# A change to a kernel

A Trainium2 kernel in raw Bass. Each change is traced through the code before it is run; then its result is given, and at the end why.

## The inputs

From the reference program:

~~~python
D_MODEL = 1024
BATCH = 1
SEQ = 512
DEPTH = 2
DEC_BATCH = 8
DEC_SEQ = 1
PAST_LEN = 256
PAGE_SIZE = 128
N_A = DEPTH // 2
N_B = DEPTH - N_A
HEAD_DIM = 64
N_HEADS = D_MODEL // (2 * HEAD_DIM)
QK_DIM = N_HEADS * 2 * HEAD_DIM
V_DIM = N_HEADS * 2 * HEAD_DIM
D_FF = ((8 * D_MODEL // 3 + 255) // 256) * 256
CONV_WIDTH = 31
ROPE_THETA = 10000.0
Q_BLOCK = 128
EPS = 1e-6
LAMBDA_STD = 0.1
kernel_name = "yoco_conformer_diffattn_step"
_drawn_inputs = setup_inputs
def setup_inputs(seed: int = 0) -> dict:
    key = jax.random.key(seed)
    ks = jax.random.split(key, 32)
    n_pages = PAST_LEN // PAGE_SIZE
    n_pool = (DEC_BATCH * n_pages * 5) // 4
    f32 = jnp.float32
    nrm = lambda k, shape, s: jax.random.normal(k, shape, f32) * s
    gain = lambda k, shape: 1.0 + 0.02 * jax.random.normal(k, shape, f32)
    page_table = jax.random.permutation(ks[5], n_pool)[:DEC_BATCH * n_pages]
    page_table = page_table.reshape(DEC_BATCH, n_pages).astype(jnp.int32)
    return {
        "x_prompt": nrm(ks[0], (BATCH, SEQ, D_MODEL), 1.0),
        "x_sample": nrm(ks[1], (DEC_BATCH, DEC_SEQ, D_MODEL), 1.0),
        "state_conv": nrm(ks[2], (N_A, DEC_BATCH, CONV_WIDTH - 1, D_MODEL), 0.5),
        "cache_k": nrm(ks[3], (n_pool, PAGE_SIZE, N_HEADS, 2 * HEAD_DIM), 1.0),
        "cache_v": nrm(ks[4], (n_pool, PAGE_SIZE, N_HEADS, 2 * HEAD_DIM), 1.0),
        "page_table": page_table,
        "norm_ffn": gain(ks[6], (DEPTH, 2, D_MODEL)),
        "ffn_w_in": nrm(ks[7], (DEPTH, 2, D_MODEL, 2 * D_FF), D_MODEL ** -0.5),
        "ffn_w_out": nrm(ks[8], (DEPTH, 2, D_FF, D_MODEL), D_FF ** -0.5),
        "norm_mix": gain(ks[9], (DEPTH, D_MODEL)),
        "conv_w_in": nrm(ks[10], (N_A, D_MODEL, 2 * D_MODEL), D_MODEL ** -0.5),
        "conv_b_in": nrm(ks[11], (N_A, 2 * D_MODEL), 0.02),
        "conv_dw": nrm(ks[12], (N_A, CONV_WIDTH, D_MODEL), CONV_WIDTH ** -0.5),
        "conv_dw_b": nrm(ks[13], (N_A, D_MODEL), 0.02),
        "conv_ln_g": gain(ks[14], (N_A, D_MODEL)),
        "conv_ln_b": nrm(ks[15], (N_A, D_MODEL), 0.02),
        "conv_w_out": nrm(ks[16], (N_A, D_MODEL, D_MODEL), D_MODEL ** -0.5),
        "conv_b_out": nrm(ks[17], (N_A, D_MODEL), 0.02),
        "kv_norm": gain(ks[18], (D_MODEL,)),
        "w_kv": nrm(ks[19], (D_MODEL, QK_DIM + V_DIM), D_MODEL ** -0.5),
        "w_q": nrm(ks[20], (N_B, D_MODEL, QK_DIM), D_MODEL ** -0.5),
        "lambda_q1": nrm(ks[21], (N_B, HEAD_DIM), LAMBDA_STD),
        "lambda_k1": nrm(ks[22], (N_B, HEAD_DIM), LAMBDA_STD),
        "lambda_q2": nrm(ks[23], (N_B, HEAD_DIM), LAMBDA_STD),
        "lambda_k2": nrm(ks[24], (N_B, HEAD_DIM), LAMBDA_STD),
        "subln_g": gain(ks[25], (N_B, 2 * HEAD_DIM)),
        "w_o": nrm(ks[26], (N_B, V_DIM, D_MODEL), V_DIM ** -0.5),
        "norm_final": gain(ks[27], (D_MODEL,)),
    }
def setup_inputs(seed=0):
    import zlib
    import numpy as np
    out = dict(_drawn_inputs(seed))
    spreads = {}
    factors = {'norm_ffn': 3.76,
     'norm_mix': 2.667,
     'conv_b_in': 2.754,
     'conv_ln_g': 3.259,
     'conv_ln_b': 2.867,
     'kv_norm': 2.906,
     'lambda_q1': 4.077,
     'lambda_k1': 6.874,
     'subln_g': 41.346,
     'norm_final': 9.702,
     'conv_b_out': 5.392}
    for name, (base, spread) in spreads.items():
        noise = np.random.default_rng([zlib.crc32(name.encode()), seed]).standard_normal(out[name].shape)
        drawn = base * np.exp(spread * noise) if base else spread * noise
        out[name] = __import__('jax').numpy.asarray(drawn.astype(out[name].dtype))
    for name, factor in factors.items():
        out[name] = (out[name] * factor).astype(out[name].dtype)
    return out
~~~

## The kernel

This version passes the check below. Parts that the changes do not touch are left out, as marked.

~~~python
import math
from contextlib import ExitStack
import numpy as np
import concourse.bass as bass
from concourse import mybir
from concourse.alu_op_type import AluOpType as ALU
F32 = mybir.dt.float32
F32R = mybir.dt.float32r
BF16 = mybir.dt.bfloat16
I32 = mybir.dt.int32
ACT = mybir.ActivationFunctionType
AX = mybir.AxisListType
P = 128
D = 1024
KD = D // P
SEQ = 512
NS = 8
T = SEQ + NS
HALF = T // 2
FF = 2816
KF = FF // P
HEADS = 8
HD = 64
CW = 31
# ... lines 25 to 31 left out
KW = KF // 2
MIX = KF - KD
NEG = -1.0e30
VEC = {}
_at = 0
for _name, _n in (("ffn", 4 * KD), ("mix", 2 * KD), ("kv", KD), ("final", KD), ("b_in", 2 * KD),
                  ("dw", CW * KD), ("dw_b", KD), ("ln_g", KD), ("ln_b", KD), ("b_out", KD), ("sub", 1)):
    VEC[_name] = _at
    _at += _n
# ... lines 41 to 47 stand in the diff
        self.kind, self.tiles, self.chunks, self.per, self.weights, self.j = kind, tiles, chunks, per, weights, j
        self.groups = chunks // 4
        self.chunk0 = self.unit0 = self.pair0 = self.h0 = self.set = self.next = None
def plan(w_in, w_out, c_in, c_out, w_kv, w_q, w_o):
    def pair(w, half):
# ... lines 53 to 60 left out
    def ffn(j):
        return [Phase("up", KD, 2 * KF, 1, pair(w_in[j // 2, j % 2], 0), j),
                Phase("down", KW, 2 * KD, 2, down(w_out[j // 2, j % 2]), j)]
    phases = (ffn(0) + [Phase("conv_in", KD, 2 * KD, 1, pair(c_in[0], 1)), Phase("conv_out", KD, KD, 1, square(c_out[0]))]
# ... lines 65 to 67 left out
    for ph in phases:
        ph.chunk0, ph.unit0, ph.pair0, ph.h0 = chunk, unit, pairs, h
        chunk += ph.chunks
        unit += ph.chunks // ph.per
        pairs += ph.chunks // 2 if ph.kind in ("up", "conv_in") else 0
        h += {"up": KF, "conv_in": KD}.get(ph.kind, 0)
        if ph.kind in ("up", "conv_in", "k", "q"):
            ph.set = sets
            sets += 1
        elif ph.kind == "v":
            ph.set = sets - 1
    for a, b in zip(phases, phases[1:]):
        a.next = b
    return phases
def trunk(nc, xT, vec_d, cst_d, rope_d, lam_d, stateT, state, cache_k, cache_v, pages, w_in, w_out, c_in, c_out,
          w_kv, w_q, w_o, y_d, conv_d, new_state_d, k_d, v_d, vs_d):
    q_dram = nc.dram_tensor("q_dram", (NS, D), F32, kind="Internal").ap()
    phases = plan(w_in, w_out, c_in, c_out, w_kv, w_q, w_o)
    KIND = {}
    for ph in phases:
        KIND.setdefault(ph.kind, []).append(ph)
    last_phase = phases[-1]
    with ExitStack() as ctx:
        def sb(name, shape, dt=F32):
            return ctx.enter_context(nc.sbuf_tensor(name, shape, dt))
        def sem(name):
            return ctx.enter_context(nc.semaphore(name))
        cursor = [-(-nc.sbuf_base // 32) * 32]
        top = cursor[0]
        def place(name, shape, dt=F32, at=None):
            size = int(np.prod(shape[1:])) * (2 if dt == BF16 else 4)
            if at is None:
                at = cursor[0]
                cursor[0] += -(-size // 32) * 32
            where[name] = (at, at + -(-size // 32) * 32)
            return nc.alloc_sbuf_tensor_at(name, shape, dt, offset=at)
        where = {}
        xg_hi = place("xg_hi", [P, KD, T], F32R)
        xg_lo = place("xg_lo", [P, KD, T], F32R)
        h_hi = place("h_hi", [P, KF, T], F32R)
        h_lo = place("h_lo", [P, KF, T], F32R)
        x = place("x", [P, KD, T])
        raw = place("raw", [P, 4, KW * P])
        w_hi = place("w_hi", [P, 2, KW * P], F32R)
        w_lo = place("w_lo", [P, 2, KW * P], F32R)
        rstd = place("rstd", [P, T])
        acc = place("acc", [P, T])
        sq = place("sq", [P, 2, T])
        t_gate = place("t_gate", [P, 2, T])
        t_act = place("t_act", [P, 2, T])
        t_out = place("t_out", [P, 2, T])
        vec = place("vec", [P, NVEC])
        cst = place("cst", [P, NCST])
        ones_d = place("ones_d", [P, P])
        ident_b = place("ident_b", [P, P], BF16)
        mask_b = place("mask_b", [P, P], BF16)
        v_s = place("v_s", [P, HEADS, NS])
        neglam = place("neglam", [P, 1])
        pairco = place("pairco", [P, 1])
        sub_g = place("sub_g", [P, 1])
        lam_s = place("lam_s", [1, 8])
        pages_s = place("pages_s", [1, NS * NPG], I32)
        mx = place("mx", [P, 2, 2])
        nmx = place("nmx", [P, 2, 2])
        lsum = place("lsum", [P, 2, 2])
        rl = place("rl", [P, 2, 2])
        rl2 = place("rl2", [P, 2])
        mx_s = place("mx_s", [P, 4])
# ... lines 136 to 141 stand in the diff
        room = MIX * T * 4
        def over(base, size, items):
            made, at = [], base
            for name, shape in items:
                made.append(place(name, shape, at=at))
                at = where[name][1]
# ... lines 148 to 157 stand in the diff
        kT, at_n, aT, s_dec, p_dec, an_dec = over(HH, room, [
            ("kT", [P, KD, T]), ("at_n", [P, 2, SEQ]), ("aT", [P, 2, SEQ]), ("s_dec", [P, NPG, NS, 2 * HEADS]),
            ("p_dec", [P, PAST + 1]), ("an_dec", [P, NS, HEADS])])
        vT, page = over(XG, 2 * KD * T * 4, [("vT", [P, SEQ // P, D]), ("page", [P, 4, D])])
        page_4, = over(where["cs_q"][0], 2 * T * 4, [("page_4", [P, D])])
        tg0 = where["t_gate"][0]
        qb, kprod = over(tg0, 6 * T * 4, [("qb", [P, 2, D]), ("kprod", [P, D])])
        av, = over(XG, SEQ // P * D * 4, [("av", [HD, D])])
        at_dec, own, dec_o, dec_sq, dec_n, z_dec = over(tg0 + D * 4, 2 * D * 4, [("at_dec", [P, NPG, NS, HD + HEADS])] + [
# ... lines 167 to 198 left out
        in_state = sem("in_state")
# ... lines 200 to 206 left out
        rope_done = sem("rope_done")
        v_turned = sem("v_turned")
        v_copied = sem("v_copied")
        vs_copied = sem("vs_copied")
# ... lines 211 to 217 stand in the diff
        conv_done = sem("conv_done")
        centred = sem("centred")
        ln_scaled = sem("ln_scaled")
        ln_done = sem("ln_done")
# ... lines 222 to 243 left out
        kred_done = sem("kred_done")
        d_new, d_scores, d_max, d_exp, d_weights = (sem(n) for n in ("d_new", "d_scores", "d_max", "d_exp", "d_weights"))
        d_turned, d_turned_read, d_out, d_squared, d_stat, d_normed = (
            sem(n) for n in ("d_turned", "d_turned_read", "d_out", "d_squared", "d_stat", "d_normed"))
# ... lines 248 to 254 stand in the diff
        N_OUT = 16 * (KD + 2)
        block = ctx.enter_context(nc.Block())
        def groups(engine, ph, body, first=False, last=False):
            a, b = int(first), ph.groups - int(last)
            if ph.groups <= 2:
                a = b = ph.groups
                for g in range(a):
                    body(g)
                return
            if first:
                body(0)
            with engine.Fori(a, b) as g:
                body(g)
            if last:
                body(ph.groups - 1)
        def wait_then_address(engine, semaphore, value):
            engine.wait_ge(semaphore, value)
            if not isinstance(value, int):
                engine.wait_ge(inputs, N_IN)
        def coming(ph, g, c):
            if c < 2:
                return ph, g, c + 2
            if isinstance(g, int) and g == ph.groups - 1:
                return (ph.next, 0, c - 2) if ph.next else None
            return ph, g + 1, c - 2
        def col(name, i):
            at = VEC[name] + i
            return vec[:, at:at + 1] if isinstance(at, int) else vec[:, bass.ds(at, 1)]
        def at(tensor, m):
            return tensor[:, m, :] if isinstance(m, int) else tensor[:, bass.ds(m, 1), :].rearrange("p a t -> p (a t)")
        def gain(s, k):
            name, i = (("ffn", 0), ("mix", 0), ("ffn", 1), ("kv", 0), ("ffn", 2), ("mix", 1), ("ffn", 3))[s]
            return col(name, KD * i + k)
# ... lines 288 to 298 left out
        def shares(m):
            return LAST_TAPS if isinstance(m, int) and m == KD - 1 else (DVE_TAPS, PE_TAPS)
        def diagonal(m, i):
            return diag[:, (m + i // PE_TAPS) % 2 if isinstance(m, int) else m, i % PE_TAPS, :]
        def fresh(ph):
            return ph.kind in ("up", "conv_in", "k", "q") and not (ph.kind == "up" and ph.j == 2)
        @block.sync
        def _(sp):
            def load_chunk(ph, g, c):
                n = ph.chunk0 + 4 * g + c
                if not (isinstance(n, int) and n < 4):
                    wait_then_address(sp, weights_ready, n - 3)
                dst = raw[:, c, 0:ph.tiles * P].rearrange("p (k c) -> p k c", c=P)
                sp.dma_start(dst, ph.weights(g, c)).then_inc(raw_full[c], 16)
            def page_of(i, cache):
                pg = sp.value_load(pages_s[0:1, i:i + 1], min_val=0, max_val=NPOOL - 1)
                return cache[bass.ds(pg, 1), :, :].rearrange("a t f -> (a t) f")
            def load_page(i):
                if i >= len(K_SLOTS):
                    sp.wait_ge(kprod_done, i - len(K_SLOTS) + 1)
                s = i % len(K_SLOTS)
                sp.dma_start(K_SLOTS[s], page_of(i, cache_k)).then_inc(k_page_full[s], 16)
            def load_q(b):
                if b >= 2:
                    sp.wait_ge(kprod_done, NPG * (b - 1))
                sp.dma_start(qb[:, b % 2, :], q_dram[b:b + 1, :].broadcast_to([P, D])).then_inc(qb_full[b % 2], 16)
            def load_v_page(i):
                if i == 0:
                    sp.wait_ge(kprod_done, NS * NPG)
                if i >= len(V_SLOTS):
                    sp.wait_ge(v_page_used, i - len(V_SLOTS) + 1)
                s = i % len(V_SLOTS)
                sp.dma_start(V_SLOTS[s], page_of(i, cache_v)).then_inc(v_page_full[s], 16)
            first_chunk = phases[0]
            sp.dma_start(vec[:, :], vec_d).then_inc(vec_in, 16)
            load_chunk(first_chunk, 0, 0)
            for i in range(len(x_in)):
                k = slice(i * KD // len(x_in), (i + 1) * KD // len(x_in))
                sp.dma_start(x[:, k, :], xT[:, k, :]).then_inc(x_in[i], 16)
            load_chunk(first_chunk, 0, 1)
            sp.dma_start(cst[:, :], cst_d).then_inc(inputs, 16)
            sp.dma_start(lam_row[0:1, :, :], lam_d).then_inc(inputs, 16)
# ... lines 341 to 346 stand in the diff
                        load_chunk(ph, 0, c)
                    sp.wait_ge(chunk_used, ph.chunk0)
                    sp.wait_ge(rope_done, 2 * KD)
                    for i in range(NS * NPG):
                        load_page(i)
                        if i == 1:
                            sp.wait_ge(q_stored, 16)
# ... lines 354 to 359 left out
                elif ph.kind == "conv_in":
                    for g in range(ph.groups):
                        for c in range(4):
                            load_chunk(ph, g, c)
                else:
                    groups(sp, ph, lambda g: [load_chunk(ph, g, c) for c in range(4)
                                              if not (ph is first_chunk and isinstance(g, int))], first=ph is first_chunk)
            sp.wait_ge(kv_out, N_KV_OUT)
            sp.wait_ge(out_done, N_OUT)
        @block.tensor
        def _(pe):
            def chunk(ph, g, c, between=(), tiles=None, halves=(0, 1)):
# ... lines 372 to 376 left out
                if part == 0 and not (isinstance(u, int) and u < 2):
                    pe.wait_ge(drained, u - 1)
                opening = isinstance(g, int) and g == 0 and c < ph.per and ph.kind != "v"
                for k in tiles or range(ph.tiles):
# ... lines 381 to 383 left out
                    if ph.kind == "down":
                        hi, lo, need = h_hi[:, kk], h_lo[:, kk], (h_ready, ph.h0 - KF + kk + 1)
                    elif ph.kind == "conv_out":
                        hi, lo, need = h_hi[:, MIX + kk], h_lo[:, MIX + kk], (h_ready, ph.h0 - KD + kk + 1)
                    elif ph.kind == "o":
# ... lines 389 to 405 left out
            def tap_products(m):
# ... lines 407 to 410 left out
                for i in range(n):
                    if i % PE_TAPS == 0:
                        pe.wait_ge(diag_made, PE_TAPS * m + min(i + PE_TAPS, n))
# ... lines 414 to 419 left out
            def layer_norm(made):
# ... lines 421 to 425 left out
                for m in range(KD):
                    pe.wait_ge(squared, 2 * KD + m + 1)
                    mean(m, sq[:, m % 2, :], ps_stat).then_inc(sq_used, 1)
# ... lines 429 to 593 left out
            for ph in phases:
                if fresh(ph):
                    sums += KD
                def body(g):
                    for c in range(4):
                        opening = isinstance(g, int) and g == 0
                        if ph is phases[0] and opening and c == 1:
                            chunk(ph, g, c, {3: lambda: variance(sums, None)})
                            spread(made + 1)
                        elif ph.kind == "o" and opening and c < 2:
                            chunk(ph, g, c, halves=(1,))
                        else:
                            chunk(ph, g, c, {2: lambda: spread(made + 1)} if opening and c == 1 and fresh(ph) else ())
                        r = 4 * g + c - 1
                        if opening and c == 0:
                            if fresh(ph) and ph is not phases[0]:
                                variance(sums, (rstd_made, made) if made else None)
                        elif ph.kind == "k":
                            rotate(r, K0 + r)
                        elif ph.kind == "q":
                            rotate(KD + r, Q0 + r)
                        elif ph.kind == "v" and r >= 0:
                            turn_v(r)
                        if ph.kind == "conv_in" and c % 2:
                            m = 2 * g + c // 2
                            if m >= 1:
                                tap_products(m - 1)
                            if m >= 3:
                                conv_mean(m - 3)
# ... lines 623 to 645 left out
        def _(act):
            def round_hi(ph, g, c):
# ... lines 648 to 652 left out
                nc.scalar.activation(w_hi[:, c % 2, 0:w], raw[:, c, 0:w], ACT.Copy).then_inc(hi_made, 1)
            def ahead(ph, g, c):
                to = coming(ph, g, c)
                if to:
                    round_hi(*to)
            def x_hi(s, m):
                nc.scalar.activation(xg_hi[:, m, :], x[:, m, :], ACT.Copy, scale=gain(s, m)).then_inc(xg_hi_made, 1)
# ... lines 660 to 667 left out
            for m in range(1, KD):
                if m >= 3:
                    act.wait_ge(summed, m - 1)
                nc.scalar.activation(sq[:, m % 2, :], x[:, m, :], ACT.Square).then_inc(squared, 1)
            act.wait_ge(inputs, N_IN)
            nc.scalar.activation(ident_b[:, :], cst[:, C_ID:C_ID + P], ACT.Copy).then_inc(mask_made, 1)
            nc.scalar.activation(mask_b[:, :], cst[:, C_MASK:C_MASK + P], ACT.Copy).then_inc(mask_made, 1)
            act.wait_ge(lam_step, 2)
            nc.scalar.activation(lam_s[0:1, 2:4], lam_s[0:1, 0:2], ACT.Exp).then_inc(lam_step, 1)
            act.dma_start(new_state_d, state[:, 1:CW - 1, :]).then_inc(out_done, 16)
            def up(ph):
                def body(g):
                    for q in range(2):
                        u, p = ph.unit0 + 4 * g + 2 * q, ph.pair0 + 2 * g + q
                        ahead(ph, g, 2 * q)
                        act.wait_ge(drained, u + 1)
                        nc.scalar.activation(t_act[:, q, :], t_gate[:, q, :], ACT.Silu).then_inc(act_done, 1)
                        ahead(ph, g, 2 * q + 1)
                        wait_then_address(act, drained, u + 2)
                        if isinstance(g, int) and g == 0 and q == 0 and ph.j in (1, 2):
                            if ph.j == 1:
                                act.wait_ge(out_done, 16 * 2)
                            else:
                                act.wait_ge(kv_out, N_KV_OUT)
                        nc.scalar.activation(at(h_hi, 2 * g + q), t_out[:, q, :], ACT.Copy).then_inc(h_hi_made, 1)
                groups(act, ph, body, first=True, last=True)
            def residual(ph):
                key = (ph.kind, ph.j)
                sums = SUMS_BEFORE[key]
                def body(g):
                    for c in range(4):
                        ahead(ph, g, c)
                        if c % ph.per == ph.per - 1:
                            m = (4 * g + c) if ph.per == 1 else 2 * g + c // 2
                            act.wait_ge(summed, sums + m - 1)
                            wait_then_address(act, drained, ph.unit0 + m + 1)
                            if SET_AFTER[key] is not None:
                                nc.scalar.activation(at(xg_hi, m), at(x, m), ACT.Copy, scale=gain(SET_AFTER[key], m)
                                                     ).then_inc(xg_hi_made, 1)
                            slot = (c if ph.per == 1 else c // 2) % 2
                            nc.scalar.activation(sq[:, slot, :], at(x, m), ACT.Square).then_inc(squared, 1)
                groups(act, ph, body, last=True)
            def conv_in(ph):
                def sigmoid(g, q):
                    wait_then_address(act, drained, ph.unit0 + 4 * g + 2 * q + 1)
                    nc.scalar.activation(t_act[:, q, :], t_gate[:, q, :], ACT.Sigmoid, bias=col("b_in", KD + 2 * g + q)
                                         ).then_inc(act_done, 1)
                def diagonals(m, slot, first, count):
                    v, _ = shares(m)
                    for i in range(first, first + count):
                        nc.scalar.activation(diagonal(slot, i), cst[:, C_ID:C_ID + P], ACT.Copy,
                                             scale=col("dw", KD * (v + i) + m)).then_inc(diag_made, 1)
                def body(g):
                    for q in range(2):
                        m = 2 * g + q
# ... lines 723 to 731 stand in the diff
                            ahead(ph, following[0], 2 * following[1] + 1)
                            if not (isinstance(m, int) and m == 0):
                                wait_then_address(act, pe_tapped, m)
                            diagonals(m + 1, 1 - q, 0, PE_TAPS)
                        else:
                            act.wait_ge(pe_tapped, m)
                            diagonals(m, q, PE_TAPS, shares(m)[1] - PE_TAPS)
# ... lines 739 to 741 left out
                diagonals(0, 0, 0, PE_TAPS)
                groups(act, ph, body, first=True, last=True)
                act.wait_ge(summed, 2 * KD)
                for m in range(KD):
# ... lines 746 to 748 left out
                    nc.scalar.activation(sq[:, m % 2, :], conv[:, m, :], ACT.Square).then_inc(squared, 1)
                act.dma_start(conv_d, tail[:, :, :]).then_inc(out_done, 16)
                for m in range(KD):
                    act.wait_ge(ln_scaled, m + 1)
                    nc.scalar.activation(t_act[:, m % 2, :], t_gate[:, m % 2, :], ACT.Silu, scale=col("ln_g", m),
                                         bias=col("ln_b", m)).then_inc(ln_done, 1)
                    act.wait_ge(ln_done, m + 1)
                    nc.scalar.activation(h_hi[:, MIX + m, :], t_act[:, m % 2, :], ACT.Copy).then_inc(h_hi_made, 1)
            def rotary(ph):
                for g in range(ph.groups):
# ... lines 759 to 768 left out
            def store_v(m):
                act.wait_ge(v_turned, m + 1)
                nc.scalar.activation(v_tok[:, m, :], ps_all[:, 6, :], ACT.Copy).then_inc(v_copied, 1)
# ... lines 772 to 786 left out
            def attention():
# ... lines 788 to 803 left out
                for s in range(STEPS + 5):
# ... lines 805 to 821 left out
                    if t == 0 and 0 <= h < HEADS:
                        act.wait_ge(o_done, h + 1)
                        nc.scalar.activation(acc[:, 0:SEQ], ps_all[:, 6, :], ACT.Copy)
                        nc.scalar.activation(sq[:, 0, 0:SEQ], ps_all[:, 6, :], ACT.Square).then_inc(o_squared, 1)
                act.wait_ge(v_page_used, NS * NPG)
                nc.scalar.activation(av[:, SEQ:D], ps_all[0:HD, 3, :], ACT.Copy).then_inc(d_av_copied, 1)
# ... lines 828 to 830 left out
                nc.scalar.activation(h_hi[:, MIX:KF, SEQ:T], dec_n[:, :].rearrange("p (h b) -> p h b", h=HEADS),
                                     ACT.Copy, scale=sub_g[:, 0:1]).then_inc(o_hi_made, 1)
# ... lines 833 to 849 left out
        def _(dve):
# ... lines 851 to 862 left out
            def ahead(ph, g, c):
                to = coming(ph, g, c)
# ... lines 865 to 870 left out
            def rms(squares=ps_var):
                made[0] += 1
                dve.wait_ge(var_done, made[0])
                nc.vector.tensor_scalar(var[:, :], squares, EPS, None, ALU.add).then_inc(var_read, 1)
# ... lines 875 to 877 left out
            def scaled(out, slot):
                return nc.vector.tensor_tensor(halves(out), unit[slot], halves(rstd[:, :]), ALU.mult)
            dve.wait_ge(vec_in, 16)
            split_lo(phases[0], 0, 0)
            for m in range(KD):
                x_lo(0, m)
            split_lo(phases[0], 0, 1)
            for m in range(1, KD):
# ... lines 886 to 888 left out
                nc.vector.tensor_tensor(acc[:, :], acc[:, :], sq[:, m % 2, :], ALU.add).then_inc(summed, 2 if m == 1 else 1)
            dve.wait_ge(inputs, N_IN)
            nc.vector.tensor_tensor(lam_prod[0:1, :, :], lam_row[0:1, 0:4:2, :], lam_row[0:1, 1:4:2, :], ALU.mult
                                    ).then_inc(lam_step, 1)
            dve.wait_ge(lam_step, 1)
            nc.vector.tensor_reduce(lam_s[0:1, 0:2], lam_prod[0:1, :, :], AX.X, ALU.add).then_inc(lam_step, 1)
# ... lines 895 to 897 left out
            nc.vector.tensor_scalar(sub_g[:, :], col("sub", 0), 1.0 - LAM_INIT, None, ALU.mult)
            def spread_lambda():
                dve.wait_ge(lam_step, 5)
                link(nc.vector.tensor_scalar(neglam[:, :], ps_all[:, 6, 0:1], float(D), None, ALU.mult))
                nc.vector.scalar_tensor_tensor(pairco[:, :], cst[:, C_ODD:C_ODD + 1], neglam[:, :], cst[:, C_EVEN:C_EVEN + 1],
                                               ALU.mult, ALU.add)
            def up(ph):
                def body(g):
                    for q in range(2):
                        n, p = ph.chunk0 + 4 * g + 2 * q, ph.pair0 + 2 * g + q
                        dve.wait_ge(chunk_used, n + 1)
                        scaled(t_gate[:, q, :], 0).then_inc(drained, 1)
                        ahead(ph, g, 2 * q)
                        dve.wait_ge(chunk_used, n + 2)
                        dve.wait_ge(act_scaled, p + 1 - KD * (ph.j > 0))
# ... lines 913 to 919 stand in the diff
                    for c in range(4):
                        last = c % ph.per == ph.per - 1
                        m = (4 * g + c) if ph.per == 1 else 2 * g + c // 2
                        slot = (c if ph.per == 1 else c // 2) % 2
                        dve.wait_ge(chunk_used, ph.chunk0 + 4 * g + c + 1)
                        if last:
                            op, by = {"down": (ALU.mult, 0.5), "o": (ALU.mult, 1.0)}.get(ph.kind) or (ALU.add, col("b_out", m))
                            xm = halves(at(x, m))
                            nc.vector.scalar_tensor_tensor(xm, unit[slot], by, xm, op, ALU.add).then_inc(drained, 1)
                        ahead(ph, g, c)
                        if last and s is not None:
                            x_lo(s, m)
                groups(dve, ph, body, last=True)
            def taps(m, q, between):
                chains = (conv[:, m, 0:SEQ] if isinstance(m, int) else conv[:, bass.ds(m, 1), 0:SEQ].rearrange("p a t -> p (a t)"),
                          conv_b[:, :])
                for j in range(shares(m)[0]):
                    if j == MID_DVE:
                        between()
                    src = glu[:, q, j:j + SEQ]
                    w = col("dw", KD * j + m)
                    out = chains[j % 2]
                    if j == 0:
                        i = nc.vector.tensor_scalar(out, src, w, col("dw_b", m), ALU.mult, ALU.add)
                    elif j == 1:
                        i = nc.vector.tensor_scalar(out, src, w, None, ALU.mult)
                    else:
                        dve.wait_ge(tapped, DVE_TAPS * m + j - 1)
                        i = nc.vector.scalar_tensor_tensor(out, src, w, out, ALU.mult, ALU.add)
                    i.then_inc(tapped, 1)
                return chains
            def finish(m, q):
                a = conv[:, m, 0:SEQ] if isinstance(m, int) else conv[:, bass.ds(m, 1), 0:SEQ].rearrange("p a t -> p (a t)")
                dve.wait_ge(pe_tapped, m + 1)
                nc.vector.tensor_tensor(a, a, ps_all[:, 4 + q, :], ALU.add).then_inc(conv_done, 1)
            def conv_in(ph):
                nc.vector.memset(glu[:, :, 0:CW - 1], 0.0).then_inc(glu_pad, 1)
                dve.wait_ge(glu_pad, 1)
                def gate(g, q):
                    dve.wait_ge(chunk_used, ph.chunk0 + 4 * g + 2 * q + 1)
                    scaled(t_gate[:, q, :], 0).then_inc(drained, 1)
                    ahead(ph, g, 2 * q)
                def body(g):
                    for q in range(2):
                        n, m, p = ph.chunk0 + 4 * g + 2 * q, 2 * g + q, ph.pair0 + 2 * g + q
                        following = None if isinstance(m, int) and m == KD - 1 else (g + q, 1 - q)
                        dve.wait_ge(chunk_used, n + 2)
                        scaled(t_out[:, q, :], 1).then_inc(drained, 1)
                        dve.wait_ge(drained, ph.unit0 + 4 * g + 2 * q + 2)
                        dve.wait_ge(act_done, p + 1)
                        nc.vector.scalar_tensor_tensor(glu[:, q, CW - 1:CW - 1 + T], t_out[:, q, :], col("b_in", m), t_act[:, q, :],
                                                       ALU.add, ALU.mult).then_inc(glu_done, 1)
# ... lines 972 to 993 stand in the diff
                dve.wait_ge(mean_done, 1)
                for m in range(KD):
                    cm = halves(conv[:, m, :])
                    nc.vector.tensor_tensor(cm, cm, ps_rot, ALU.subtract).then_inc(centred, 1)
# ... lines 998 to 1004 left out
                for m in range(KD):
                    nc.vector.tensor_tensor(t_gate[:, m % 2, :], conv[:, m, :], rstd[:, :], ALU.mult).then_inc(ln_scaled, 1)
# ... lines 1007 to 1009 left out
            def rotary(ph):
                r0 = 0 if ph.kind == "k" else KD
                cs = cs_k if ph.kind == "k" else cs_q
                def sine(r):
                    dve.wait_ge(rot_done, r + 1)
                    nc.vector.tensor_tensor(halves(t_out[:, r % 2, :]), ps_rot, halves(cs[:, 1, :]), ALU.mult
                                            ).then_inc(sin_done, 1)
                for g in range(ph.groups):
# ... lines 1018 to 1029 left out
            def v(ph):
                for g in range(ph.groups):
# ... lines 1032 to 1045 left out
            def attention():
                def maxima(s):
# ... lines 1048 to 1050 left out
                    nc.vector.tensor_scalar(nmx[:, s % 2, :], mx[:, s % 2, :], -SCALE, None, ALU.mult).then_inc(max_done, 1)
                def combine(s):
# ... lines 1053 to 1059 left out
                    nc.vector.scalar_tensor_tensor(at_n[:, e, 0:keys], pr[:, e, 0, 0:keys], rl[:, e, 0:1], pr[:, e, 1, 0:keys],
                                                   ALU.mult, ALU.add).then_inc(a_done, 1)
                def own_scores():
                    nc.vector.memset(z_dec[:, :, :, :], 0.0).then_inc(d_new, 1)
                    dve.wait_ge(d_new, 1)
                    for c in range(2):
                        rows = slice(c * HD, (c + 1) * HD)
                        nc.vector.scalar_tensor_tensor(z_dec[rows, :, :, c].rearrange("p b h -> p h b"), qT[rows, :, SEQ:T], float(D),
                                                       kT[rows, :, SEQ:T], ALU.mult, ALU.mult).then_inc(d_new, 1)
                def sample_maxima():
                    dve.wait_ge(d_scores, 1)
                    nc.vector.tensor_reduce(mx_s[:, 0:1], ps_all[:, 7, 0:PAST + 1], AX.X, ALU.max).then_inc(d_max, 1)
                    dve.wait_ge(d_max, 1)
                    nc.vector.tensor_scalar(mx_s[:, 1:2], mx_s[:, 0:1], -SCALE, None, ALU.mult).then_inc(d_max, 1)
                def sample_weights():
# ... lines 1075 to 1077 left out
                    nc.vector.tensor_scalar(p_dec[:, :], p_dec[:, :], mx_s[:, 0:1], None, ALU.mult).then_inc(d_weights, 1)
                def take_weights():
# ... lines 1080 to 1084 left out
                    nc.vector.tensor_tensor(own[:, :].rearrange("p (h b) -> p h b", h=HEADS), an_dec[:, :, :].rearrange("p b h -> p h b"),
                                            v_s[:, :, :], ALU.mult).then_inc(d_out, 1)
                maxima(0)
                maxima(1)
                for s in range(STEPS + 6):
# ... lines 1090 to 1094 left out
                    if t == 0 and 0 <= h < HEADS:
                        dve.wait_ge(o_stat, h + 1)
                        nc.vector.tensor_scalar(var[:, 0:SEQ // P], ps_all[:, 7, 0:SEQ // P], D / P, EPS, ALU.mult, ALU.add).then_inc(o_var, 1)
                    if t == 1 and 0 <= h < HEADS:
                        dve.wait_ge(o_spread, h + 1)
                        nc.vector.tensor_tensor(sq[:, 1, 0:SEQ], ps_all[:, 7, :], acc[:, 0:SEQ], ALU.mult).then_inc(o_normed, 1)
                    h, t = divmod(s - 9, 4)
                    if t == 0 and 0 <= h < HEADS:
                        dve.wait_ge(o_hi_made, h + 1)
                        nc.vector.scalar_tensor_tensor(h_lo[:, MIX + h, 0:SEQ], sq[:, 1, 0:SEQ], sub_g[:, 0:1], h_hi[:, MIX + h, 0:SEQ],
                                                       ALU.mult, ALU.subtract).then_inc(o_lo_made, 1)
# ... lines 1106 to 1113 left out
                    if 4 <= s < 4 + NS * NPG:
                        b, g = divmod(s - 4, NPG)
                        dve.wait_ge(kprod_done, s - 3)
                        nc.vector.tensor_reduce(s_dec[:, g, b, :], kprod[:, :].rearrange("p (j d) -> p j d", d=HD), AX.X,
                                                ALU.add).then_inc(kred_done, 1)
# ... lines 1119 to 1122 left out
                nc.vector.tensor_tensor(dec_o[:, :], ps_all[:, 6, 0:HD], own[:, :], ALU.add).then_inc(d_out, 1)
                dve.wait_ge(d_stat, 1)
                nc.vector.tensor_scalar(var[0:HD, 0:1], ps_all[0:HD, 4, 0:1], D / P, EPS, ALU.mult, ALU.add).then_inc(d_inv, 1)
                dve.wait_ge(d_spread, 1)
                nc.vector.tensor_tensor(dec_n[:, :], ps_all[:, 4, 0:HD], dec_o[:, :], ALU.mult).then_inc(d_normed, 1)
                dve.wait_ge(o_hi_made, HEADS + 1)
                nc.vector.scalar_tensor_tensor(h_lo[:, MIX:KF, SEQ:T], dec_n[:, :].rearrange("p (h b) -> p h b", h=HEADS),
                                               sub_g[:, 0:1], h_hi[:, MIX:KF, SEQ:T], ALU.mult, ALU.subtract).then_inc(o_lo_made, 1)
            for ph in phases:
                if fresh(ph):
                    rms()
                if ph.kind == "up":
                    up(ph)
                    if ph is phases[0]:
                        spread_lambda()
                elif ph.kind == "conv_in":
                    conv_in(ph)
                elif ph.kind in ("k", "q"):
# ... lines 1141 to 1143 left out
                elif ph.kind == "v":
# ... lines 1145 to 1148 left out
            for m in range(KD):
                nc.vector.scalar_tensor_tensor(x[:, m, :], x[:, m, :], col("final", m), rstd[:, :], ALU.mult, ALU.mult
                                               ).then_inc(final_done, 1)
        @block.gpsimd
        def _(pool):
# ... lines 1154 to 1156 left out
            def add_tile(m, src):
                if m == 0:
                    i = nc.gpsimd.tensor_copy(acc[:, :], src)
                else:
                    pool.wait_ge(summed, sums[0])
                    i = nc.gpsimd.tensor_tensor(acc[:, :], acc[:, :], src, ALU.add)
                i.then_inc(summed, 1)
                sums[0] += 1
            def add_squares():
                for m in range(KD):
                    squares[0] += 1
                    pool.wait_ge(squared, squares[0])
                    add_tile(m, sq[:, m % 2, :])
            def up(ph):
                def body(g):
                    for q in range(2):
                        p = ph.pair0 + 2 * g + q
                        pool.wait_ge(act_done, p + 1)
                        nc.gpsimd.tensor_tensor(t_gate[:, q, :], t_act[:, q, :], rstd[:, :], ALU.mult).then_inc(act_scaled, 1)
                        pool.wait_ge(h_hi_made, ph.h0 + 2 * g + q + 1)
                        nc.gpsimd.tensor_tensor(at(h_lo, 2 * g + q), t_out[:, q, :], at(h_hi, 2 * g + q), ALU.subtract
# ... lines 1178 to 1188 stand in the diff
                    pool.wait_ge(kv_out, N_KV_OUT)
                    pool.dma_start(kT[:, :, :], k_d).then_inc(in_kt, 16)
            def conv_in(ph):
                squares[0] += KD
                rms()
            def rotary(ph):
                r0, u0 = (0, K0) if ph.kind == "k" else (KD, Q0)
                cs, out = (cs_k, k_new) if ph.kind == "k" else (cs_q, qT)
                def both(r):
                    pool.wait_ge(sin_done, r + 1)
                    pool.wait_ge(cos_done, r + 1)
                    nc.gpsimd.tensor_tensor(out[:, r - r0, :], t_act[:, r % 2, :], t_out[:, r % 2, :], ALU.add
                                            ).then_inc(rope_done, 1)
                pool.wait_ge(in_rope[ph.kind == "q"], 16)
                for r in range(r0, r0 + KD):
                    pool.wait_ge(drained, u0 + r - r0 + 1)
                    nc.gpsimd.tensor_tensor(t_act[:, r % 2, :], t_gate[:, r % 2, :], cs[:, 0, :], ALU.mult).then_inc(cos_done, 1)
# ... lines 1206 to 1208 left out
            def attention():
# ... lines 1210 to 1214 left out
                for i in range(NS * NPG):
# ... lines 1216 to 1221 left out
                    nc.gpsimd.tensor_tensor(kprod[:, :], K_SLOTS[i % len(K_SLOTS)], qb[:, b % 2, :], ALU.mult
# ... lines 1223 to 1238 left out
            for ph in phases:
# ... lines 1240 to 1250 left out
                elif ph.kind == "v":
                    for m in range(KD):
                        pool.wait_ge(drained, V0 + m + 1)
                        nc.gpsimd.tensor_copy(v_s[:, m, :], t_gate[:, m % 2, SEQ:T]).then_inc(vs_copied, 1)
# ... lines 1255 to 1257 left out
def kernel(**inputs):
# ... lines 1259 to 1300 left out
    y, k, v_s, tail = tokens(r["y"]), tokens(r["k_new_out"]), tokens(r["v_new_s"]), tokens(r["conv_tail"])
# ... lines 1302 to 1306 left out
~~~

## The check

Each version is built for the chip and then run in the instruction-level simulator with its race detector on. The run must end, and the outputs must be finite and agree with the reference within bounds. A version can fail by a data race, a semaphore race, a deadlock, NaN or inf, wrong values, a read of memory that it has not written, or a refusal by the build. The simulator fills memory that was never written with NaN and refuses most reads of bytes that still belong to an earlier tile.

## Change 1, to the kernel above

~~~diff
--- before.py
+++ after.py
@@ -41,7 +41,7 @@
 NVEC = _at
 C_ID, C_ROT, C_MASK, C_PAIR, C_EVEN, C_ODD = 0, P, 2 * P, 3 * P, 3 * P + HD, 3 * P + HD + 1
 NCST = C_ODD + 1
-DVE_TAPS, PE_TAPS = 20, 11
+DVE_TAPS, PE_TAPS = 21, 10
 LAST_TAPS = (18, 13)
 class Phase:
     def __init__(self, kind, tiles, chunks, per, weights, j=0):
@@ -136,6 +136,7 @@
         var = place("var", [P, 6])
         inv = place("inv", [P, 6])
         minus_half = place("minus_half", [P, 6])
+        state_sum = place("state_sum", [P, KD, NS])
         assert cursor[0] <= nc.sbuf_usable_end, cursor[0]
         sb("fence", [P, (cursor[0] - top) // 4])
         XG, HH, HL = where["xg_hi"][0], where["h_hi"][0], where["h_lo"][0]
@@ -148,10 +149,12 @@
             assert at <= base + size, (items, at - base - size)
             return made
         lam_row, lam_prod = over(HH, room, [("lam_row", [1, 4, HD]), ("lam_prod", [1, 2, HD])])
-        conv, window = over(HL, room, [("conv", [P, KD, T]), ("window", [P, KD, CW, NS])])
-        glu, conv_b, swin, tail, diag = over(HH, room, [
-            ("glu", [P, 2, CW - 1 + T]), ("conv_b", [P, SEQ]), ("swin", [P, CW, NS]),
-            ("tail", [P, KD, CW - 1 + NS]), ("diag", [P, 2, PE_TAPS, P])])
+        conv, = over(HL, room, [("conv", [P, KD, T])])
+        glu, conv_b, tail, diag = over(HH, room, [
+            ("glu", [P, 2, CW - 1 + T]), ("conv_b", [P, SEQ]), ("tail", [P, KD, CW - 1 + NS]), ("diag", [P, 2, PE_TAPS, P])])
+        STATE_TILES = 4
+        past, = over(HH + (KF - STATE_TILES) * T * 4, STATE_TILES * T * 4, [("past", [P, KD, CW - 1, NS])])
+        weighed, = over(where["sq"][0], 2 * T * 4, [("weighed", [P, CW - 1, NS])])
         k_new, = over(HL, room, [("k_new", [P, KD, T])])
         cs_k, v_tok = over(HH, room, [("cs_k", [P, 2, T]), ("v_tok", [P, KD, SEQ])])
         qT, cs_q, pr = over(HL, room, [("qT", [P, KD, T]), ("cs_q", [P, 2, T]), ("pr", [P, 2, 2, SEQ])])
@@ -211,7 +214,6 @@
         kv_out = sem("kv_out")
         out_done = sem("out_done")
         glu_done = sem("glu_done")
-        win_filled = sem("win_filled")
         tapped = sem("tapped")
         diag_made = sem("diag_made")
         pe_tapped = sem("pe_tapped")
@@ -248,7 +250,9 @@
         d_inv, d_spread = sem("d_inv"), sem("d_spread")
         d_cleared, d_av_copied, d_av_turned = sem("d_cleared"), sem("d_av_copied"), sem("d_av_turned")
         glu_pad = sem("glu_pad")
-        win_done = sem("win_done")
+        weighed_done = sem("weighed_done")
+        state_added = sem("state_added")
+        state_ready = sem("state_ready")
         final_done = sem("final_done")
         N_IN = 16 * 3
         N_KV_OUT = 16 * (2 * KD + 1)
@@ -341,6 +345,7 @@
             sp.dma_start(pages_s[0:1, :], pages).then_inc(inputs, 16)
             load_chunk(first_chunk, 0, 2)
             load_chunk(first_chunk, 0, 3)
+            sp.dma_start(past[:, :, :, :], stateT).then_inc(in_state, 16)
             for ph in phases:
                 if ph.kind == "o":
                     for c in range(4):
@@ -723,9 +728,6 @@
                         following = None if isinstance(m, int) and m == KD - 1 else (g + q, 1 - q)
                         act.wait_ge(glu_done, m + 1)
                         nc.scalar.activation(at(tail, m), glu[:, q, SEQ:CW - 1 + T], ACT.Copy)
-                        win = window[:, m] if isinstance(m, int) else window[:, bass.ds(m, 1)].rearrange("p a j b -> p (a j) b")
-                        nc.scalar.activation(win[:, CW - 1, :], glu[:, q, CW - 1 + SEQ:CW - 1 + T], ACT.Copy
-                                             ).then_inc(win_filled, 1)
                         if following:
                             ahead(ph, following[0], 2 * following[1])
                             sigmoid(*following)
@@ -913,7 +915,26 @@
                         nc.vector.tensor_tensor(halves(t_out[:, q, :]), unit[1], halves(t_gate[:, q, :]), ALU.mult
                                                 ).then_inc(drained, 1)
                         ahead(ph, g, 2 * q + 1)
-                groups(dve, ph, body, last=True)
+                def past_taps(g):
+                    m = g - 1
+                    dve.wait_ge(in_state, 16)
+                    w = vec[:, bass.ds(VEC["dw"] + m, CW - 1, KD)]
+                    nc.vector.tensor_tensor(weighed[:, :, :], past[:, bass.ds(m, 1)].rearrange("p a j b -> p (a j) b"),
+                                            w.unsqueeze(2).broadcast_to([P, CW - 1, NS]), ALU.mult).then_inc(weighed_done, 1)
+                    dve.wait_ge(weighed_done, g)
+                    to = state_sum[:, bass.ds(m, 1), :].rearrange("p a b -> p (a b)")
+                    nc.vector.tensor_reduce(to, weighed[:, :, :].rearrange("p j b -> p b j"), AX.X, ALU.add).then_inc(state_added, 1)
+                    dve.wait_ge(state_added, g)
+                    nc.vector.tensor_scalar(to, to, col("dw_b", m), None, ALU.add).then_inc(state_ready, 1)
+                if ph is phases[0]:
+                    body(0)
+                    with dve.Fori(1, KD + 1) as g:
+                        body(g)
+                        past_taps(g)
+                    for g in range(KD + 1, ph.groups):
+                        body(g)
+                else:
+                    groups(dve, ph, body, last=True)
             def residual(ph):
                 s = SET_AFTER[ph.kind, ph.j]
                 def body(g):
@@ -972,22 +993,14 @@
                         ahead(ph, g, 2 * q + 1)
                         dve.wait_ge(glu_done, m + 1)
                         a, b = taps(m, q, lambda: following and gate(*following))
-                        win = window[:, m] if isinstance(m, int) else window[:, bass.ds(m, 1)].rearrange("p a j b -> p (a j) b")
-                        dve.wait_ge(win_filled, m + 1)
-                        w = vec[:, VEC["dw"] + m:VEC["dw"] + m + KD * (CW - 1) + 1:KD] if isinstance(m, int) else \
-                            vec[:, bass.ds(VEC["dw"] + m, CW, KD)]
-                        nc.vector.tensor_tensor(swin[:, :, :], win, w.unsqueeze(2).broadcast_to([P, CW, NS]), ALU.mult
-                                                ).then_inc(win_done, 1)
+                        cs = conv[:, m, SEQ:T] if isinstance(m, int) else conv[:, bass.ds(m, 1), SEQ:T].rearrange("p a t -> p (a t)")
+                        nc.vector.scalar_tensor_tensor(cs, glu[:, q, CW - 1 + SEQ:CW - 1 + T], col("dw", KD * (CW - 1) + m),
+                                                       at(state_sum, m), ALU.mult, ALU.add)
                         dve.wait_ge(tapped, DVE_TAPS * m + shares(m)[0])
-                        dve.wait_ge(win_done, 2 * m + 1)
                         nc.vector.tensor_tensor(a, a, b, ALU.add)
-                        cs = conv[:, m, SEQ:T] if isinstance(m, int) else conv[:, bass.ds(m, 1), SEQ:T].rearrange("p a t -> p (a t)")
-                        nc.vector.tensor_reduce(cs, swin[:, :, :].rearrange("p j b -> p b j"), AX.X, ALU.add).then_inc(win_done, 1)
-                        dve.wait_ge(win_done, 2 * m + 2)
-                        nc.vector.tensor_scalar(cs, cs, col("dw_b", m), None, ALU.add)
                         if not (isinstance(m, int) and m == 0):
                             finish(m - 1, 1 - q)
-                dve.wait_ge(in_state, 16)
+                dve.wait_ge(state_ready, KD)
                 gate(0, 0)
                 groups(dve, ph, body, first=True, last=True)
                 finish(KD - 1, (KD - 1) % 2)
@@ -1178,11 +1191,9 @@
                                                 ).then_inc(h_ready, 1)
                 groups(pool, ph, body)
             def load_for(ph):
-                if ph.kind in ("conv_in", "k", "q"):
+                if ph.kind in ("k", "q"):
                     pool.wait_ge(chunk_used, ph.chunk0)
-                if ph.kind == "conv_in":
-                    pool.dma_start(window[:, :, 0:CW - 1, :], stateT).then_inc(in_state, 16)
-                elif ph.kind == "k":
+                if ph.kind == "k":
                     pool.dma_start(cs_k[:, :, :], rope_d).then_inc(in_rope[0], 16)
                 elif ph.kind == "q":
                     pool.dma_start(cs_q[:, :, :], rope_d).then_inc(in_rope[1], 16)
~~~

### Trace

1. Hunks in order.
- Constants: `DVE_TAPS, PE_TAPS` go from 20, 11 to 21, 10. `LAST_TAPS` stays (18, 13).
- Placement: `state_sum` [P, 8, 8] is new.
- Overlays: `window` and `swin` go. `past` [P, 8, 30, 8] lies over `h_hi` tiles 18 to 21, `weighed` [P, 30, 8] lies over `sq`, and `diag` shrinks.
- Semaphores: `win_filled` and `win_done` go; `weighed_done`, `state_added` and `state_ready` come.
- SP loads `past`, incrementing `in_state`.
- ACT loses the window copy.
- DVE `up` gains `past_taps`, with a new loop split in phase 0.
- DVE `conv_in` replaces multiply, reduce and bias with one `scalar_tensor_tensor`, and two `win_done` waits go.
- Pool loses the state DMA and its wait.

2. Does SBUF hold another 256 bytes?
- The two xg tensors and `x` take 49920, `h_hi` and `h_lo` 91520, `raw` 22528, `w_hi` and `w_lo` 22528: 186496.
- `rstd` and `acc` add 4160, and `sq` with the three t tensors 16640: 207296.
- `vec` (361 floats) pads to 1472 and `cst` (450) to 1824: 210592.
- `ones_d`, `ident_b`, `mask_b` and `v_s` add 1280: 211872.
- Four 32-byte places and `pages_s` (64) give 212064, nine more 32-byte places 212352, and `state_sum` 212608.
- The Trainium skill's SBUF page gives about 208 KiB usable, so about 200 bytes remain above the base. The base value is not printed; no refusal follows from this.

3. Overlays. `past` needs 7680 of 8320 bytes. `weighed` needs 960 of 4160. The conv_in set needs about 4416 + 2048 + 1216 + 10240, under 29120. All fit.

4. Is `past` overwritten before it is read?
- ACT writes `h_hi` tile 18 at g = 9, q = 0 after `drained` 38.
- DVE makes increments 37 and 38 in `body(9)`, after `past_taps(8)`.
- That call passed `dve.wait_ge(weighed_done, g)` with g = 8, so every read of `past` is complete.
- The DMA write is covered by `dve.wait_ge(in_state, 16)`. `lam_row` and `lam_prod` lie in tile 0.

5. `weighed` over `sq`. DVE's startup reads of `sq` precede `rms()`, whose `var_done` depends on those sums. ACT next writes `sq` in phase 1, after `drained` ≥ `ph.unit0 + 1`. DVE reaches that increment only after `state_added` 8. The overlay is ordered.

6. Loop split. `up` has 44 chunks, 11 groups. The order is `body(0)`, register trips 1 to 8, then 9 and 10. `past_taps` has m = 0 in trip 1, 3 in trip 4 and 7 in trip 8. Each counter reaches exactly g, so no wait is short. The strided `vec` slice takes taps 0 to 29, the same form as before with 30 instead of 31. Bias is added once, and tap 30 comes from `col("dw", KD * (CW - 1) + m)`. The operands `cs`, `glu[..., 542:550]` and `at(state_sum, m)` are all [P, 8] in SBUF. `state_ready` 8 covers `state_sum`.

7. Tap counts. For m = 0 to 6, 21 + 10 = 31; for m = 7, 18 + 13 = 31. PE waits `diag_made` 80 and then 83 for m = 7. ACT makes 8 × 10 and then 3. The extra three go to slot (1 + 1) % 2 = 0, guarded by `act.wait_ge(pe_tapped, m)` with 7. `tapped` for m = 7 starts from 147, which matches seven earlier 21s.

8. Does losing `win_filled` free `glu` too early? ACT's tail copy of m reads `glu[:, q]`, and DVE rewrites that slot at m + 2. That write follows `dve.wait_ge(act_done, p + 1)`. The matching sigmoid is issued in ACT's body m + 1, behind tail copy m, and the skill's PSUM page calls ScalarE's queue strict FIFO. PE's reads are closed by `finish(m)` waiting `pe_tapped` m + 1. For the tail DMA, ACT's later `diag_made` increments feed PE, then DVE, then ACT's conv reads.

9. Pool's removed wait. `past` no longer lies over PE-read bytes, and DVE's first conv write follows `dve.wait_ge(chunk_used, ph.chunk0 + ...)` in `gate`. No protection is missing there.

10. Which orderings went with the `win_done` waits? The old sequence for each m was:
- `nc.vector.tensor_tensor(a, a, b, ALU.add)`, without an increment;
- the reduce, incrementing `win_done`;
- `dve.wait_ge(win_done, 2 * m + 2)`.

Passing that wait proved the reduce, and the add ahead of it, complete. `finish(m)` later reads `a`. In the new code nothing after the add in that body signals its completion back to DVE.

11. Is the add of m still waited for before `finish(m)`? For m = 0, body 1 issues `scaled(t_out...)` and then `dve.wait_ge(drained, ph.unit0 + 4 * g + 2 * q + 2)`. That increment comes from a DVE instruction behind the add, so `finish(0)` is safe. A middle trip, m = 3, is the same through body 4.

12. Last trip, m = 7. After 18 taps DVE waits `tapped` 165, adds into `conv[:, 7, 0:512]`, and runs `finish(6)`, which waits `pe_tapped` 7 and increments `conv_done`. After the loop, `finish(7)` waits `pe_tapped` 8 and reads and rewrites the same `a`. No DVE wait there covers the add or `finish(6)`.

13. Could `pe_tapped` 8 imply the add? PE's products for m = 7 need `diag_made` 83, which ACT makes after `pe_tapped` 7, and `glu`, done before DVE's taps. Neither depends on the add. A `conv_mean(6)` ahead of them would, but the printed order is `tap_products(m - 1)` before `conv_mean(m - 3)`; the closing PE lines are left out.

14. Does one instruction between suffice? The skill's VectorE page says DRAIN does not make same-engine read-after-write safe, and reports that one intervening DVE operation removed the stale read on silicon. That is a measurement, not a semaphore ordering. In `taps`, operation j waits for operation j − 2 through `tapped`, also with one instruction between. The kernel treats that distance as needing a semaphore, and the race detector probably does too.

15. Weighing. Placement, counts, shapes and cross-engine lifetimes close. The one open access is `finish(KD - 1, ...)` reading the result of the m = 7 add, formerly covered by `win_done` 16. It exists on every schedule, ahead of any output. The forecast is a data race on `conv[:, 7, 0:512]`. The doubt is whether the detector accepts VectorE order with one instruction between, or whether the unseen PE tail supplies an order.

Verdict before the run: it fails with a data race (chance of passing: 33 in 100).

### Result

The version failed with a data race.

~~~text
RaceCondition: Single-core race (core 0)
READ(conv_86) without proper synchronization with prior op WRITE(conv_86) which is DVE instruction #399, but this READ is only synchronized with DVE instructions through #397.
Prior Instruction I-11919 : DVE TensorTensor wait:S[tapped]>=165 out=[dt.float32@conv_86_set+3640:[[4160, 128], [1, 512]]] in=[dt.float32@conv_86_set+3640:[[4160, 128], [1, 512]], dt.float32@conv_b_88_set:[[512, 128], [1, 512]]] op=AluOpType.add 
Current Instruction I-11923 : DVE TensorTensor wait:S[pe_tapped]>=8 out=[dt.float32@conv_86_set+3640:[[4160, 128], [1, 512]]] in=[dt.float32@conv_86_set+3640:[[4160, 128], [1, 512]], dt.float32@ps_all_set+2560:[[4096, 128], [1, 512]]] op=AluOpType.add  update:S[conv_done]++1
~~~

## Trying a fix

Step 12 named this fault. WRITE #399, I-11919, is the m = 7 add; I-11923 is `finish(KD - 1, ...)`; `tapped` 165 reaches only tap #397. The repair needs a completion wait: `finish(6)` follows the add on DVE and makes `conv_done` 7, so waiting for that suffices.

~~~diff
--- before.py
+++ after.py
@@ -1004,4 +1004,5 @@
                 gate(0, 0)
                 groups(dve, ph, body, first=True, last=True)
+                dve.wait_ge(conv_done, KD - 1)
                 finish(KD - 1, (KD - 1) % 2)
                 dve.wait_ge(mean_done, 1)
~~~

Seven calls of `finish`, m = 0 to 6, bring `conv_done` to 7 before the wait, so it can be met; the eighth increment is issued after it. Earlier adds stay covered by the `drained` wait in the next body. No space or semaphore is added. The remaining risk is an increment of `conv_done` in a left-out line, or a later fault that the race hid; both look unlikely. Chance of passing: 91 in 100.

The patched version passed the check.

The run confirms that a wait for the seventh `conv_done` orders the m = 7 add before its reader; the patched version was not run on a chip. The patch cures the fault. The start of the last `finish` now awaits the completion of `finish(6)`. The forecast guessed that no left-out line increments `conv_done`; the pass fits that but does not prove it.

## Why change 1 failed

The deciding rule comes from the message: a DVE read needs a proven order after an earlier DVE write of the same bytes, and program order alone does not count.

The kernel before the change has the same unmarked add. There the reduce behind it incremented `win_done`, and the wait for 2m + 2 proved both complete, so for the m = 7 add the removed pair was the only protection.

On a chip, the Trainium skill's VectorE page says one intervening DVE operation removed the stale read in its measurements. `finish(6)` stands between, so likely only the checker objects; that pair was not run on a chip.

The trace in hindsight. Steps 10 to 12 decided it and hold: the removed `win_done` wait, the `drained` wait that still covers m = 0 to 6, and the last trip without either.

Step 13 rested partly on left-out PE lines; the result shows that they supply no order that the checker accepts. Step 14 guessed at the detector with "probably", and the message settles that one intervening operation is not enough for it. Step 2 left the SBUF base open; the version built and ran, so 212608 bytes plus the base fit. Step 9 gave a false reason: `past` lies over `h_hi` tiles 18 to 21, which PE reads in the first `down` phase. The load needs no wait on PE because it comes before the first use of those tiles, and step 4 orders their first rewrite after the reads of `past`. In step 15, "ahead of any output" is too wide, since ACT starts the `new_state_d` DMA before the first phase; the forecast does not turn on it. The pass of the patched version showed no second fault behind the first.

To carry over. When a change removes a same-engine semaphore wait together with its instruction, list every earlier write that the wait also proved complete. Then check that its next reader has another order in every trip, above all in the last trip and after the loop, where no further body supplies another wait.
